# A change to a kernel

A Trainium2 kernel in Tile for eight cores. Each change is traced through the code before it is run; then its result is given, and at the end why.

## The inputs

From the reference program:

~~~python
D_MODEL = 1024
BATCH = 1
SEQ = 2048
DEPTH = 1
CHUNK = 64
N_MEM = 256
HEAD_DIM = 64
N_Q_HEADS = 8
N_KV_HEADS = 2
Q_PER_KV = N_Q_HEADS // N_KV_HEADS
WINDOW = 128
WINDOW_CHUNKS = WINDOW // CHUNK
ATTN_WIDTH = N_Q_HEADS * HEAD_DIM
KV_WIDTH = N_KV_HEADS * HEAD_DIM
POOL_WINDOWS = (2, 4, 8, 16)
POOL_GROUPS = len(POOL_WINDOWS)
POOL_WIDTH = D_MODEL // 2
POOL_GROUP_DIM = POOL_WIDTH // POOL_GROUPS
N_X_HEADS = 4
X_HEAD_DIM = D_MODEL // 8
X_WIDTH = N_X_HEADS * X_HEAD_DIM
N_BRANCHES = 3
IN_WIDTH = ATTN_WIDTH + 2 * KV_WIDTH + POOL_WIDTH + X_WIDTH
D_FF = 4 * D_MODEL
EPS = 1e-6
NEG_INF = -1e30
kernel_name = "gated_hybrid_window_pool_memory_block"
_drawn_inputs = setup_float32
def setup_float32(seed: int = 0) -> dict:
    key = jax.random.key(0)
    ks = jax.random.split(key, 20)
    f32 = jnp.float32
    def nrm(k, shape, fan_in):
        return jax.random.normal(k, shape, f32) * (fan_in ** -0.5)
    def gain(k, shape):
        return 1.0 + 0.02 * jax.random.normal(k, shape, f32)
    return {
        "x": jax.random.normal(ks[0], (BATCH, SEQ, D_MODEL), f32),
        "mem": jax.random.normal(ks[1], (BATCH, N_MEM, D_MODEL), f32),
        "norm_mix_g": gain(ks[2], (DEPTH, D_MODEL)),
        "norm_mem_g": gain(ks[3], (DEPTH, D_MODEL)),
        "w_in": nrm(ks[4], (DEPTH, D_MODEL, IN_WIDTH), D_MODEL),
        "attn_sinks": 0.5 * jax.random.normal(ks[5], (DEPTH, N_Q_HEADS), f32),
        "w_pool": nrm(ks[6], (DEPTH, POOL_GROUPS, POOL_GROUP_DIM, POOL_GROUP_DIM), POOL_GROUP_DIM),
        "pool_scale": gain(ks[7], (DEPTH, POOL_WIDTH)),
        "w_mem_kv": nrm(ks[8], (DEPTH, D_MODEL, 2 * X_WIDTH), D_MODEL),
        "w_branch_attn": nrm(ks[9], (DEPTH, ATTN_WIDTH, D_MODEL), ATTN_WIDTH),
        "w_branch_pool": nrm(ks[10], (DEPTH, POOL_WIDTH, D_MODEL), POOL_WIDTH),
        "w_branch_mem": nrm(ks[11], (DEPTH, X_WIDTH, D_MODEL), X_WIDTH),
        "w_gate": nrm(ks[12], (DEPTH, D_MODEL, N_BRANCHES * D_MODEL), D_MODEL),
        "b_gate": 0.02 * jax.random.normal(ks[13], (DEPTH, N_BRANCHES * D_MODEL), f32),
        "w_out": nrm(ks[14], (DEPTH, D_MODEL, D_MODEL), D_MODEL),
        "norm_mlp_g": gain(ks[15], (DEPTH, D_MODEL)),
        "w_up": nrm(ks[16], (DEPTH, D_MODEL, D_FF), D_MODEL),
        "w_down": nrm(ks[17], (DEPTH, D_FF, D_MODEL), D_FF),
        "norm_final_g": gain(ks[18], (D_MODEL,)),
    }
def setup_float32(seed=0):
    import zlib
    import numpy as np
    out = dict(_drawn_inputs(seed))
    spreads = {}
    factors = {'norm_mix_g': 5.168,
     'norm_mem_g': 8.0,
     'attn_sinks': 8.0,
     'pool_scale': 17.467,
     'b_gate': 8.0,
     'norm_mlp_g': 14.234,
     'norm_final_g': 8.449}
    for name, (base, spread) in spreads.items():
        noise = np.random.default_rng([zlib.crc32(name.encode()), seed]).standard_normal(out[name].shape)
        drawn = base * np.exp(spread * noise) if base else spread * noise
        out[name] = __import__('jax').numpy.asarray(drawn.astype(out[name].dtype))
    for name, factor in factors.items():
        out[name] = (out[name] * factor).astype(out[name].dtype)
    return out
def setup_inputs():
    return {k: jnp.asarray(v).astype(jnp.bfloat16) for k, v in setup_float32(0).items()}
~~~

## The kernel

This version passes the check below.

~~~python
import numpy as np
import concourse.bass as bass
import concourse.tile as tile
from concourse import mybir
F32 = mybir.dt.float32
BF = mybir.dt.bfloat16
AF = mybir.ActivationFunctionType
OP = mybir.AluOpType
AX = mybir.AxisListType
NCORE = 8
EPS = 1e-6
ALL = ("core_a", "core_b", "hbm")
def input_shard_spec():
    return {"w_mem_kv": (None, None, ALL)}
def _alibi_table():
    t = np.zeros((128, 2, 2, 128), np.float32)
    q = np.arange(64)[:, None]
    k = np.arange(128)[None, :]
    dist = np.abs(q + 64 - k).astype(np.float32)
    for g in range(2):
        for jp in range(2):
            for jj in range(2):
                head = g * 4 + jp * 2 + jj
                t[jj * 64:(jj + 1) * 64, g, jp, :] = -(2.0 ** -(head + 1)) * dist
    return t.reshape(128, 512)
def _core_table():
    t = np.zeros((NCORE, 128, 68), np.float32)
    for c in range(NCORE):
        t[c, :, 0] = 0.0 if c == 0 else 1.0
        t[c, :, 1] = -1e30 if c == 0 else 0.0
        t[c, :, 2] = -0.5
        for gi, w in enumerate((2, 4, 8, 16)):
            for j in range(16):
                cnt = min(w, c * 256 + j + 1)
                t[c, :, 4 + gi * 16 + j] = 1.0 / cnt
    return t
def kernel(tc, ins, outs):
    nc = tc.nc
    out = outs[0]
    x = ins["x"][0]
    mem = ins["mem"][0]
    pid = nc.sync.partition_id()
    alibi_d = nc.inline_tensor(_alibi_table(), name="alibi_tab")
    core_d = nc.inline_tensor(_core_table(), name="core_tab")
    ident_d = nc.inline_tensor(np.eye(128, dtype=np.float32), name="ident_tab")
    from contextlib import ExitStack
    with ExitStack() as es:
        cp = es.enter_context(tc.tile_pool(name="const", bufs=1))
        wp = es.enter_context(tc.tile_pool(name="w", bufs=8))
        ap_ = es.enter_context(tc.tile_pool(name="act", bufs=1))
        tp = es.enter_context(tc.tile_pool(name="tmp", bufs=3))
        ees = ExitStack()
        pp = es.enter_context(tc.tile_pool(name="ps", bufs=8, space=bass.MemoryType.PSUM))
        ep = ees.enter_context(tc.tile_pool(name="early", bufs=1))
        def psf():
            return pp.tile([128, 512], F32, name="ps", tag="ps")
        def psb():
            return pp.tile([128, 1024], BF, name="psb", tag="ps")
        xm = []
        core = cp.tile([128, 68], F32, name="core")
        for rb in range(2):
            t = ap_.tile([128, 1024], BF, name=f"xm{rb}")
            nc.sync.dma_start(out=t[:], in_=x[bass.ds(pid * 256 + rb * 128, 128), :])
            xm.append(t)
        xh = ep.tile([64, 1024], BF, name="xh")
        nc.sync.dma_start(out=xh[:], in_=x[bass.ds(((pid * 4 + 31) % 32) * 64, 64), :])
        nc.sync.dma_start(out=core[:], in_=core_d[bass.ds(pid, 1), :, :].rearrange("o p f -> (o p) f"))
        identf = cp.tile([128, 128], F32, name="identf")
        nc.scalar.dma_start(out=identf[:], in_=ident_d[:, :])
        vst = cp.tile([52, 128], BF, name="vst")
        for nm, r0, n in (("norm_mix_g", 0, 8), ("norm_mem_g", 8, 8), ("norm_mlp_g", 16, 8), ("b_gate", 24, 24), ("pool_scale", 48, 4)):
            nc.scalar.dma_start(out=vst[r0:r0 + n, :], in_=ins[nm].rearrange("o (k p) -> (o k) p", p=128))
        def wtile(src_ap, kk, cols):
            t = wp.tile([128, 8 * 512], BF, name="w", tag="w")
            v = t[:, :kk * cols].rearrange("p (k c) -> p k c", k=kk)
            nc.sync.dma_start(out=v, in_=src_ap.rearrange("(k p) c -> p k c", p=128))
            return v
        w_in = ins["w_in"][0]
        wkv = wtile(w_in[:, 512:768], 8, 256)
        wq = wtile(w_in[:, 0:512], 8, 512)
        memt = []
        for i in range(2):
            t = ep.tile([128, 1024], BF, name=f"mem{i}")
            nc.sync.dma_start(out=t[:], in_=mem[i * 128:(i + 1) * 128, :])
            memt.append(t)
        wmk = wtile(ins["w_mem_kv"][0], 8, 128)
        wu = wtile(w_in[:, 768:1280], 8, 512)
        wqx = wtile(w_in[:, 1280:1792], 8, 512)
        alibi = cp.tile([128, 512], F32, name="alibi")
        nc.scalar.dma_start(out=alibi[:], in_=alibi_d[:, :])
        sinkt = cp.tile([128, 4], BF, name="sinkt")
        sk = ins["attn_sinks"][0].rearrange("(a b) -> a b", b=2)
        for jj in range(2):
            src = sk[:, jj:jj + 1].rearrange("a b -> b a")
            nc.scalar.dma_start(out=sinkt[jj * 64:(jj + 1) * 64, :], in_=src.to_broadcast([64, 4]))
        wpool = cp.tile([128, 4, 128], BF, name="wpool")
        nc.scalar.dma_start(out=wpool[:], in_=ins["w_pool"][0].rearrange("g c d -> c g d"))
        gfin = cp.tile([128, 1024], BF, name="gfin")
        nc.scalar.dma_start(out=gfin[:], in_=ins["norm_final_g"].rearrange("(o d) -> o d", o=1).to_broadcast([128, 1024]))
        ident = cp.tile([128, 128], BF, name="ident")
        nc.vector.tensor_copy(ident[:], identf[:])
        vp = psb()
        nc.tensor.transpose(vp[:, :52], vst[:], ident[:52, :52])
        vec = cp.tile([128, 52], F32, name="vec")
        nc.vector.tensor_copy(vec[:], vp[:, :52])
        bgh = cp.tile([128, 24], F32, name="bgh")
        nc.vector.tensor_scalar(bgh[:], vec[:, 24:48], 0.5, None, OP.mult)
        g_mix, g_mem, g_mlp, pscale = vec[:, 0:8], vec[:, 8:16], vec[:, 16:24], vec[:, 48:52]
        mhalf = core[:, 2:3]
        def rstd_of(ss, rows, name, mask=None):
            v = tp.tile([128, 1], F32, name="rs_v", tag="rs_v")
            nc.vector.tensor_scalar(v[:rows, :], ss, 1.0 / 1024, EPS, OP.mult, OP.add)
            r = tp.tile([128, 1], F32, name="rs_r", tag="rs_r")
            nc.gpsimd.tensor_tensor(r[:rows, :], v[:rows, :], mhalf[:rows, :], OP.pow)
            if mask is not None:
                nc.vector.tensor_tensor(r[:rows, :], r[:rows, :], mask, OP.mult)
            return r
        def norm_T(src, rows, g, dst, mask=None):
            junk = tp.tile([128, 1024], BF, name="junk", tag="junk")
            ss = tp.tile([128, 1], F32, name="ss", tag="ss")
            nc.scalar.activation(junk[:rows, :], src, AF.Square, accum_out=ss[:rows, :])
            r = rstd_of(ss[:rows, :], rows, "r", mask)
            hn = tp.tile([128, 1024], BF, name="hn", tag="hn")
            nc.vector.tensor_scalar(hn[:rows, :], src, r[:rows, :], None, OP.mult)
            p = psb().rearrange("p (k r) -> p k r", k=8)
            for kt in range(8):
                nc.tensor.transpose(p[:, kt, :rows], hn[:rows, kt * 128:(kt + 1) * 128], ident[:rows, :rows])
            nc.vector.tensor_tensor(dst, p[:, :, :rows], g[:, :, None].to_broadcast([128, 8, rows]), OP.mult)
        hT = ap_.tile([128, 8, 320], BF, name="hT")
        norm_T(xm[0][:], 128, g_mix, hT[:, :, 64:192])
        norm_T(xm[1][:], 128, g_mix, hT[:, :, 192:320])
        norm_T(xh[:], 64, g_mix, hT[:, :, 0:64], mask=core[:64, 0:1])
        def mm8(ps, w, cols, rhs):
            for kt in range(8):
                nc.tensor.matmul(ps, w[:, kt, cols], rhs[:, kt, :], start=kt == 0, stop=kt == 7)
        kT = ep.tile([128, 320], BF, name="kT")
        vT = ep.tile([128, 320], BF, name="vT")
        for i, dst in enumerate((kT, vT)):
            p = psf()
            mm8(p[:, :320], wkv, slice(i * 128, (i + 1) * 128), hT)
            nc.scalar.copy(dst[:], p[:, :320])
        V = ep.tile([128, 4, 128], BF, name="V")
        p = psb()
        for n in range(4):
            nc.tensor.transpose(p[:, n * 128:(n + 1) * 128], vT[:, n * 64:n * 64 + 128], ident[:])
        nc.scalar.copy(V[:].rearrange("p n d -> p (n d)"), p[:, :512])
        hM = hT[:, :, 64:320]
        qT = ep.tile([128, 4, 4, 64], BF, name="qT")
        wqp = ep.tile([128, 4, 8, 128], BF, name="wqp")
        for g in range(2):
            for j in range(4):
                nc.any.tensor_copy(wqp[:, j, :, g * 64:(g + 1) * 64], wq[:, :, g * 256 + j * 64:g * 256 + (j + 1) * 64])
        for j in range(4):
            p = psf()
            for kt in range(8):
                nc.tensor.matmul(p[:, :256], wqp[:, j, kt, :], hM[:, kt, :], start=kt == 0, stop=kt == 7)
            nc.scalar.copy(qT[:, :, j, :], p[:, :256].rearrange("p (n q) -> p n q", n=4))
        memT = ep.tile([128, 8, 256], BF, name="memT")
        for i in range(2):
            norm_T(memt[i][:], 128, g_mem, memT[:, :, i * 128:(i + 1) * 128])
        mine = ep.tile([128, 256], BF, name="mine")
        p = psf()
        mm8(p[:, :256], wmk, slice(0, 128), memT)
        nc.vector.tensor_copy(mine[:], p[:, :256])
        mkv = ep.tile([128, 8, 256], BF, name="mkv")
        with tc.collective(replica_groups=[list(range(8))], shared_outs=[mkv[:]], sems=1) as cc:
            (recv,) = cc.sems
            cc.remote_dma_broadcast_einops(mkv[:], mine[:], remote_sem=recv, repeat="R p f -> S p R f")
            cc.wait_inc(recv, 16, acquire=[mkv[:]])
        uT = ep.tile([128, 4, 272], F32, name="uT")
        for gi in range(4):
            p = psf()
            mm8(p[:, :272], wu, slice(gi * 128, (gi + 1) * 128), hT[:, :, 48:320])
            nc.scalar.copy(uT[:, gi, :], p[:, :272])
        qxT = ep.tile([128, 4, 256], BF, name="qxT")
        for h in range(4):
            p = psf()
            mm8(p[:, :256], wqx, slice(h * 128, (h + 1) * 128), hM)
            nc.scalar.copy(qxT[:, h, :], p[:, :256])
        biasA = cp.tile([128, 2, 512], F32, name="biasA")
        al3 = alibi[:].rearrange("p (g f) -> p g f", g=2)
        for nn in range(2):
            nc.gpsimd.tensor_copy(biasA[:, :, nn * 256:(nn + 1) * 256], al3)
        bm = biasA[:].rearrange("p g (n j k) -> p g n j k", n=2, j=2)[:, :, 0, :, 0:64]
        for g in range(2):
            nc.vector.tensor_scalar(bm[:, g], bm[:, g], core[:, 1:2], None, OP.add)
        sinkb = cp.tile([128, 2, 2, 2], F32, name="sinkb")
        for nn in range(2):
            nc.vector.tensor_copy(sinkb[:, :, nn, :], sinkt[:].rearrange("p (g j) -> p g j", g=2))
        PT = ep.tile([128, 2, 4, 256], BF, name="PT")
        for npair in range(2):
            sps = [psf(), psf()]
            for nn in range(2):
                n = npair * 2 + nn
                for jp in range(2):
                    for g in range(2):
                        nc.tensor.matmul(
                            sps[g][:, (nn * 2 + jp) * 128:(nn * 2 + jp + 1) * 128],
                            qT[g * 64:(g + 1) * 64, n, 2 * jp:2 * jp + 2, :],
                            kT[g * 64:(g + 1) * 64, n * 64:n * 64 + 128], start=True, stop=True)
            for g in range(2):
                s = tp.tile([128, 512], F32, name="s", tag="s")
                if npair == 0:
                    in1 = biasA[:, g, :]
                    nc.vector.scalar_tensor_tensor(s[:], sps[g][:], 0.125, in1, OP.mult, OP.add)
                else:
                    in1 = al3[:, g, None, :].to_broadcast([128, 2, 256])
                    nc.vector.scalar_tensor_tensor(
                        s[:].rearrange("p (n f) -> p n f", n=2), sps[g][:].rearrange("p (n f) -> p n f", n=2),
                        0.125, in1, OP.mult, OP.add)
                s3 = s[:].rearrange("p (b k) -> p b k", b=4)
                mx = tp.tile([128, 4], F32, name="mx", tag="mx")
                nc.vector.tensor_reduce(mx[:], s3, AX.X, OP.max)
                skb = sinkb[:, g].rearrange("p n j -> p (n j)")
                nc.vector.tensor_tensor(mx[:], mx[:], skb, OP.max)
                nmx = tp.tile([128, 4], F32, name="nmx", tag="nmx")
                nc.vector.tensor_scalar(nmx[:], mx[:], -1.0, None, OP.mult)
                es_ = tp.tile([128, 4], F32, name="es_", tag="es_")
                nc.vector.tensor_tensor(es_[:], skb, mx[:], OP.subtract)
                nc.scalar.activation(es_[:], es_[:], AF.Exp)
                e = tp.tile([128, 512], F32, name="e", tag="e")
                sm = tp.tile([128, 4], F32, name="sm", tag="sm")
                for b in range(4):
                    nc.scalar.activation(e[:, b * 128:(b + 1) * 128], s3[:, b, :], AF.Exp, bias=nmx[:, b:b + 1], accum_out=sm[:, b:b + 1])
                nc.vector.tensor_tensor(sm[:], sm[:], es_[:], OP.add)
                nc.vector.reciprocal(sm[:], sm[:])
                pr = tp.tile([128, 512], BF, name="pr", tag="pr")
                nc.gpsimd.tensor_tensor(pr[:].rearrange("p (b k) -> p b k", b=4), e[:].rearrange("p (b k) -> p b k", b=4),
                                        sm[:, :, None].to_broadcast([128, 4, 128]), OP.mult)
                p = psb()
                for b in range(4):
                    nc.tensor.transpose(p[:, b * 128:(b + 1) * 128], pr[:, b * 128:(b + 1) * 128], ident[:])
                nc.vector.tensor_copy(PT[:, g, npair * 2:npair * 2 + 2, :].rearrange("p n f -> p (n f)"), p[:, :512])
        yaT = ep.tile([128, 4, 256], BF, name="yaT")
        for npair in range(2):
            p = psf()
            for nn in range(2):
                n = npair * 2 + nn
                for g in range(2):
                    nc.tensor.matmul(p[g * 64:(g + 1) * 64, nn * 256:(nn + 1) * 256], V[:, n, g * 64:(g + 1) * 64],
                                     PT[:, g, n, :], start=True, stop=True)
            for nn in range(2):
                n = npair * 2 + nn
                nc.vector.tensor_copy(yaT[:, :, n * 64:(n + 1) * 64], p[:, nn * 256:(nn + 1) * 256].rearrange("p (j q) -> p j q", j=4))
        ypT = ep.tile([128, 4, 256], BF, name="ypT")
        for gi in range(4):
            cur = uT[:, gi, :]
            w = 1
            for _ in range(gi + 1):
                nx = tp.tile([128, 272], F32, name="sw", tag="sw")
                lo = 2 * w - 1
                nc.gpsimd.tensor_tensor(nx[:, lo:], cur[:, lo:], cur[:, lo - w:272 - w], OP.add)
                cur = nx[:]
                w *= 2
            pl = tp.tile([128, 256], BF, name="pl", tag="pl")
            nc.vector.scalar_tensor_tensor(pl[:, 16:], cur[:, 32:272], 1.0 / w, uT[:, gi, 32:272], OP.mult, OP.subtract)
            fx = tp.tile([128, 16], F32, name="fx", tag="fx")
            nc.vector.tensor_tensor(fx[:], cur[:, 16:32], core[:, 4 + gi * 16:20 + gi * 16], OP.mult)
            nc.vector.tensor_tensor(pl[:, :16], fx[:], uT[:, gi, 16:32], OP.subtract)
            p = psf()
            nc.tensor.matmul(p[:, :256], wpool[:, gi, :], pl[:], start=True, stop=True)
            nc.scalar.activation(ypT[:, gi, :], p[:, :256], AF.Copy, scale=pscale[:, gi:gi + 1])
        mv = ep.tile([128, 2, 4, 128], BF, name="mv")
        for kb in range(2):
            p = psb()
            for h in range(4):
                nc.tensor.transpose(p[:, h * 128:(h + 1) * 128], mkv[:, 4 + h, kb * 128:(kb + 1) * 128], ident[:])
            nc.vector.tensor_copy(mv[:, kb].rearrange("p h d -> p (h d)"), p[:, :512])
        sc = 128.0 ** -0.5
        ymT = ep.tile([128, 4, 256], BF, name="ymT")
        for h in range(4):
            ps_ = psf()
            for qb in range(2):
                nc.tensor.matmul(ps_[:, qb * 256:(qb + 1) * 256], qxT[:, h, qb * 128:(qb + 1) * 128], mkv[:, h, :], start=True, stop=True)
            mx = tp.tile([128, 2], F32, name="mmx", tag="mmx")
            nc.vector.tensor_reduce(mx[:], ps_[:].rearrange("p (b k) -> p b k", b=2), AX.X, OP.max)
            nc.vector.tensor_scalar(mx[:], mx[:], -sc, None, OP.mult)
            e = tp.tile([128, 512], F32, name="e", tag="e")
            sm = tp.tile([128, 2], F32, name="msm", tag="msm")
            for qb in range(2):
                nc.scalar.activation(e[:, qb * 256:(qb + 1) * 256], ps_[:, qb * 256:(qb + 1) * 256], AF.Exp,
                                     bias=mx[:, qb:qb + 1], scale=sc, accum_out=sm[:, qb:qb + 1])
            nc.vector.reciprocal(sm[:], sm[:])
            pr = tp.tile([128, 512], BF, name="pr", tag="pr")
            for qb in range(2):
                nc.vector.tensor_scalar(pr[:, qb * 256:(qb + 1) * 256], e[:, qb * 256:(qb + 1) * 256], sm[:, qb:qb + 1], None, OP.mult)
            p = psb()
            p3 = p[:, :512].rearrange("p (k q) -> p k q", k=2)
            for kb in range(2):
                for qb in range(2):
                    nc.tensor.transpose(p3[:, kb, qb * 128:(qb + 1) * 128], pr[:, qb * 256 + kb * 128:qb * 256 + (kb + 1) * 128], ident[:])
            mpt = tp.tile([128, 512], BF, name="mpt", tag="mpt")
            nc.vector.tensor_copy(mpt[:], p[:, :512])
            p = psf()
            for kb in range(2):
                nc.tensor.matmul(p[:, :256], mv[:, kb, h, :], mpt[:, kb * 256:(kb + 1) * 256], start=kb == 0, stop=kb == 1)
            nc.scalar.copy(ymT[:, h, :], p[:, :256])
        w_gate = ins["w_gate"][0]
        wb_src = [ins["w_branch_attn"][0], ins["w_branch_pool"][0], ins["w_branch_mem"][0]]
        wg = {}
        for b in range(3):
            wg[b, 0] = wtile(w_gate[:, b * 1024:b * 1024 + 512], 8, 512)
        ta = wp.tile([128, 8 * 512], BF, name="w", tag="w")
        tav = ta[:].rearrange("p (k c) -> p k c", k=4)
        for g in range(2):
            nc.sync.dma_start(out=tav[g * 64:(g + 1) * 64], in_=wb_src[0][g * 256:(g + 1) * 256, :].rearrange("(j d) c -> d j c", d=64))
        wb = [tav, wtile(wb_src[1], 4, 1024), wtile(wb_src[2], 4, 1024)]
        for b in range(3):
            wg[b, 1] = wtile(w_gate[:, b * 1024 + 512:(b + 1) * 1024], 8, 512)
        ys = [yaT, ypT, ymT]
        mT = ap_.tile([128, 8, 256], BF, name="mT")
        for c in range(8):
            prods = []
            for b in range(3):
                p = psf()
                mm8(p[:, :256], wg[b, c // 4], slice((c % 4) * 128, (c % 4 + 1) * 128), hM)
                gt = tp.tile([128, 256], F32, name="gt", tag="gt", bufs=6)
                nc.scalar.activation(gt[:], p[:, :256], AF.Tanh, bias=bgh[:, b * 8 + c:b * 8 + c + 1], scale=0.5)
                p2 = psf()
                for kt in range(4):
                    nc.tensor.matmul(p2[:, :256], wb[b][:, kt, c * 128:(c + 1) * 128], ys[b][:, kt, :], start=kt == 0, stop=kt == 3)
                pd = tp.tile([128, 256], F32, name="pd", tag="pd", bufs=6)
                nc.vector.scalar_tensor_tensor(pd[:], gt[:], 1.0, p2[:, :256], OP.add, OP.mult)
                prods.append(pd)
            nc.gpsimd.tensor_tensor(prods[0][:], prods[0][:], prods[1][:], OP.add)
            nc.gpsimd.tensor_tensor(mT[:, c, :], prods[0][:], prods[2][:], OP.add)
        w_out = ins["w_out"][0]
        wo = [wtile(w_out[:, ch * 512:(ch + 1) * 512], 8, 512) for ch in range(2)]
        hmT = ap_.tile([128, 8, 256], BF, name="hmT")
        x2 = [ap_.tile([128, 1024], F32, name=f"x2_{rb}") for rb in range(2)]
        for rb in range(2):
            for ch in range(2):
                p = psf()
                for kt in range(8):
                    nc.tensor.matmul(p[:], mT[:, kt, rb * 128:(rb + 1) * 128], wo[ch][:, kt, :], start=kt == 0, stop=kt == 7)
                cs = slice(ch * 512, (ch + 1) * 512)
                nc.vector.scalar_tensor_tensor(x2[rb][:, cs], p[:], 0.5, xm[rb][:, cs], OP.mult, OP.add)
            norm_T(x2[rb][:], 128, g_mlp, hmT[:, :, rb * 128:(rb + 1) * 128])
        ees.close()
        lp = es.enter_context(tc.tile_pool(name="late", bufs=1, reuse_waits="tile"))
        w_up, w_down = ins["w_up"][0], ins["w_down"][0]
        upT = lp.tile([128, 32, 256], BF, name="upT")
        for fc in range(8):
            wu_ = wtile(w_up[:, fc * 512:(fc + 1) * 512], 8, 512)
            for fp in range(2):
                p = psf()
                for f in range(2):
                    mm8(p[:, f * 256:(f + 1) * 256], wu_, slice((fp * 2 + f) * 128, (fp * 2 + f + 1) * 128), hmT)
                r = tp.tile([128, 512], F32, name="r", tag="s")
                nc.vector.tensor_scalar(r[:], p[:], 0.0, None, OP.max)
                f0 = fc * 4 + fp * 2
                nc.scalar.activation(upT[:, f0:f0 + 2, :].rearrange("p f r -> p (f r)"), r[:], AF.Square)
        wd = [wtile(w_down[i * 512:(i + 1) * 512, :], 4, 1024) for i in range(8)]
        for rb in range(2):
            pd = [psf(), psf()]
            for f in range(32):
                for ch in range(2):
                    nc.tensor.matmul(pd[ch][:], upT[:, f, rb * 128:(rb + 1) * 128], wd[f // 4][:, f % 4, ch * 512:(ch + 1) * 512],
                                     start=f == 0, stop=f == 31)
            ss = tp.tile([128, 2], F32, name="ss2", tag="ss2")
            for ch in range(2):
                cs = slice(ch * 512, (ch + 1) * 512)
                nc.vector.tensor_tensor(x2[rb][:, cs], pd[ch][:], x2[rb][:, cs], OP.add)
                junk = tp.tile([128, 1024], BF, name="junk", tag="junk")
                nc.scalar.activation(junk[:, cs], x2[rb][:, cs], AF.Square, accum_out=ss[:, ch:ch + 1])
            nc.vector.tensor_tensor(ss[:, 0:1], ss[:, 0:1], ss[:, 1:2], OP.add)
            r = rstd_of(ss[:, 0:1], 128, "rf")
            o = ap_.tile([128, 1024], BF, name=f"o{rb}")
            nc.vector.scalar_tensor_tensor(o[:], x2[rb][:], r[:], gfin[:], OP.mult, OP.mult)
            every = lp.tile([128, 8, 1024], BF, name=f"every{rb}")
            with tc.collective(replica_groups=[list(range(8))], shared_outs=[every[:]], sems=1) as cc:
                (recv,) = cc.sems
                cc.remote_dma_broadcast_einops(every[:], o[:], remote_sem=recv, repeat="R p f -> S p R f")
                cc.wait_inc(recv, 16, acquire=[every[:]])
            nc.sync.dma_start(out=out[0].rearrange("(r b p) d -> b p r d", r=8, b=2)[rb], in_=every[:])
~~~

## The check

Each version is built for the chip and then run in the instruction-level simulator with its race detector on. The run must end, and the outputs must be finite and agree with the reference within bounds. A version can fail by a data race, a semaphore race, a deadlock, NaN or inf, wrong values, a read of memory that it has not written, or a refusal by the build. The simulator fills memory that was never written with NaN and refuses most reads of bytes that still belong to an earlier tile. Tile gives a tile its slot at its first write; tiles of one tag take their slots in the order in which the code first writes them, while other ready work may be reordered; a deadlock over slots is found when the kernel is built.

## Change 1, to the kernel above

~~~diff
--- before.py
+++ after.py
@@ -46,16 +46,16 @@
     from contextlib import ExitStack
     with ExitStack() as es:
         cp = es.enter_context(tc.tile_pool(name="const", bufs=1))
-        wp = es.enter_context(tc.tile_pool(name="w", bufs=8))
+        wp = es.enter_context(tc.tile_pool(name="w", bufs=10))
         ap_ = es.enter_context(tc.tile_pool(name="act", bufs=1))
-        tp = es.enter_context(tc.tile_pool(name="tmp", bufs=3))
+        tp = es.enter_context(tc.tile_pool(name="tmp", bufs=2))
         ees = ExitStack()
-        pp = es.enter_context(tc.tile_pool(name="ps", bufs=8, space=bass.MemoryType.PSUM))
+        pp = es.enter_context(tc.tile_pool(name="ps", bufs=2, space=bass.MemoryType.PSUM))
         ep = ees.enter_context(tc.tile_pool(name="early", bufs=1))
-        def psf():
-            return pp.tile([128, 512], F32, name="ps", tag="ps")
+        def psf(tag="mm"):
+            return pp.tile([128, 512], F32, name="ps_" + tag, tag=tag, bufs={"mm": 4, "at": 2, "tr": 2}[tag])
         def psb():
-            return pp.tile([128, 1024], BF, name="psb", tag="ps")
+            return pp.tile([128, 1024], BF, name="psb", tag="tr", bufs=2)
         xm = []
         core = cp.tile([128, 68], F32, name="core")
         for rb in range(2):
@@ -86,6 +86,19 @@
         wmk = wtile(ins["w_mem_kv"][0], 8, 128)
         wu = wtile(w_in[:, 768:1280], 8, 512)
         wqx = wtile(w_in[:, 1280:1792], 8, 512)
+        w_gate = ins["w_gate"][0]
+        wb_src = [ins["w_branch_attn"][0], ins["w_branch_pool"][0], ins["w_branch_mem"][0]]
+        wg = {}
+        for hf in range(2):
+            for b in range(3):
+                wg[b, hf] = wtile(w_gate[:, b * 1024 + hf * 512:b * 1024 + (hf + 1) * 512], 8, 512)
+        ta = wp.tile([128, 8 * 512], BF, name="w", tag="w")
+        tav = ta[:].rearrange("p (k c) -> p k c", k=4)
+        for g in range(2):
+            nc.sync.dma_start(out=tav[g * 64:(g + 1) * 64], in_=wb_src[0][g * 256:(g + 1) * 256, :].rearrange("(j d) c -> d j c", d=64))
+        wb = [tav, wtile(wb_src[1], 4, 1024), wtile(wb_src[2], 4, 1024)]
+        w_out = ins["w_out"][0]
+        wo = [wtile(w_out[:, ch * 512:(ch + 1) * 512], 8, 512) for ch in range(2)]
         alibi = cp.tile([128, 512], F32, name="alibi")
         nc.scalar.dma_start(out=alibi[:], in_=alibi_d[:, :])
         sinkt = cp.tile([128, 4], BF, name="sinkt")
@@ -146,7 +159,7 @@
         nc.scalar.copy(V[:].rearrange("p n d -> p (n d)"), p[:, :512])
         hM = hT[:, :, 64:320]
         qT = ep.tile([128, 4, 4, 64], BF, name="qT")
-        wqp = ep.tile([128, 4, 8, 128], BF, name="wqp")
+        wqp = wp.tile([128, 4, 8, 128], BF, name="w", tag="w")
         for g in range(2):
             for j in range(4):
                 nc.any.tensor_copy(wqp[:, j, :, g * 64:(g + 1) * 64], wq[:, :, g * 256 + j * 64:g * 256 + (j + 1) * 64])
@@ -189,7 +202,7 @@
             nc.vector.tensor_copy(sinkb[:, :, nn, :], sinkt[:].rearrange("p (g j) -> p g j", g=2))
         PT = ep.tile([128, 2, 4, 256], BF, name="PT")
         for npair in range(2):
-            sps = [psf(), psf()]
+            sps = [psf("at"), psf("at")]
             for nn in range(2):
                 n = npair * 2 + nn
                 for jp in range(2):
@@ -269,7 +282,7 @@
         sc = 128.0 ** -0.5
         ymT = ep.tile([128, 4, 256], BF, name="ymT")
         for h in range(4):
-            ps_ = psf()
+            ps_ = psf("at")
             for qb in range(2):
                 nc.tensor.matmul(ps_[:, qb * 256:(qb + 1) * 256], qxT[:, h, qb * 128:(qb + 1) * 128], mkv[:, h, :], start=True, stop=True)
             mx = tp.tile([128, 2], F32, name="mmx", tag="mmx")
@@ -295,37 +308,31 @@
             for kb in range(2):
                 nc.tensor.matmul(p[:, :256], mv[:, kb, h, :], mpt[:, kb * 256:(kb + 1) * 256], start=kb == 0, stop=kb == 1)
             nc.scalar.copy(ymT[:, h, :], p[:, :256])
-        w_gate = ins["w_gate"][0]
-        wb_src = [ins["w_branch_attn"][0], ins["w_branch_pool"][0], ins["w_branch_mem"][0]]
-        wg = {}
-        for b in range(3):
-            wg[b, 0] = wtile(w_gate[:, b * 1024:b * 1024 + 512], 8, 512)
-        ta = wp.tile([128, 8 * 512], BF, name="w", tag="w")
-        tav = ta[:].rearrange("p (k c) -> p k c", k=4)
-        for g in range(2):
-            nc.sync.dma_start(out=tav[g * 64:(g + 1) * 64], in_=wb_src[0][g * 256:(g + 1) * 256, :].rearrange("(j d) c -> d j c", d=64))
-        wb = [tav, wtile(wb_src[1], 4, 1024), wtile(wb_src[2], 4, 1024)]
-        for b in range(3):
-            wg[b, 1] = wtile(w_gate[:, b * 1024 + 512:(b + 1) * 1024], 8, 512)
         ys = [yaT, ypT, ymT]
         mT = ap_.tile([128, 8, 256], BF, name="mT")
-        for c in range(8):
+        gT = ep.tile([128, 24, 256], F32, name="gT")
+        for hf in range(2):
+            for b in range(3):
+                for cp2 in range(2):
+                    p = psf()
+                    for i in range(2):
+                        cc_ = cp2 * 2 + i
+                        mm8(p[:, i * 256:(i + 1) * 256], wg[b, hf], slice(cc_ * 128, (cc_ + 1) * 128), hM)
+                    for i in range(2):
+                        gi = b * 8 + hf * 4 + cp2 * 2 + i
+                        nc.scalar.activation(gT[:, gi, :], p[:, i * 256:(i + 1) * 256], AF.Tanh, bias=bgh[:, gi:gi + 1], scale=0.5)
+        for c in range(0, 8, 2):
             prods = []
             for b in range(3):
-                p = psf()
-                mm8(p[:, :256], wg[b, c // 4], slice((c % 4) * 128, (c % 4 + 1) * 128), hM)
-                gt = tp.tile([128, 256], F32, name="gt", tag="gt", bufs=6)
-                nc.scalar.activation(gt[:], p[:, :256], AF.Tanh, bias=bgh[:, b * 8 + c:b * 8 + c + 1], scale=0.5)
                 p2 = psf()
-                for kt in range(4):
-                    nc.tensor.matmul(p2[:, :256], wb[b][:, kt, c * 128:(c + 1) * 128], ys[b][:, kt, :], start=kt == 0, stop=kt == 3)
-                pd = tp.tile([128, 256], F32, name="pd", tag="pd", bufs=6)
-                nc.vector.scalar_tensor_tensor(pd[:], gt[:], 1.0, p2[:, :256], OP.add, OP.mult)
+                for i in range(2):
+                    for kt in range(4):
+                        nc.tensor.matmul(p2[:, i * 256:(i + 1) * 256], wb[b][:, kt, (c + i) * 128:(c + i + 1) * 128], ys[b][:, kt, :], start=kt == 0, stop=kt == 3)
+                pd = tp.tile([128, 512], F32, name="pd", tag="pd", bufs=4)
+                nc.vector.scalar_tensor_tensor(pd[:], gT[:, b * 8 + c:b * 8 + c + 2, :].rearrange("p c r -> p (c r)"), 1.0, p2[:], OP.add, OP.mult)
                 prods.append(pd)
             nc.gpsimd.tensor_tensor(prods[0][:], prods[0][:], prods[1][:], OP.add)
-            nc.gpsimd.tensor_tensor(mT[:, c, :], prods[0][:], prods[2][:], OP.add)
-        w_out = ins["w_out"][0]
-        wo = [wtile(w_out[:, ch * 512:(ch + 1) * 512], 8, 512) for ch in range(2)]
+            nc.gpsimd.tensor_tensor(mT[:, c:c + 2, :].rearrange("p c r -> p (c r)"), prods[0][:], prods[2][:], OP.add)
         hmT = ap_.tile([128, 8, 256], BF, name="hmT")
         x2 = [ap_.tile([128, 1024], F32, name=f"x2_{rb}") for rb in range(2)]
         for rb in range(2):
@@ -352,7 +359,7 @@
                 nc.scalar.activation(upT[:, f0:f0 + 2, :].rearrange("p f r -> p (f r)"), r[:], AF.Square)
         wd = [wtile(w_down[i * 512:(i + 1) * 512, :], 4, 1024) for i in range(8)]
         for rb in range(2):
-            pd = [psf(), psf()]
+            pd = [psf("at" if rb else "mm") for _ in range(2)]
             for f in range(32):
                 for ch in range(2):
                     nc.tensor.matmul(pd[ch][:], upT[:, f, rb * 128:(rb + 1) * 128], wd[f // 4][:, f % 4, ch * 512:(ch + 1) * 512],
@@ -367,7 +374,7 @@
             r = rstd_of(ss[:, 0:1], 128, "rf")
             o = ap_.tile([128, 1024], BF, name=f"o{rb}")
             nc.vector.scalar_tensor_tensor(o[:], x2[rb][:], r[:], gfin[:], OP.mult, OP.mult)
-            every = lp.tile([128, 8, 1024], BF, name=f"every{rb}")
+            every = lp.tile([128, 8, 1024], BF, name="every")
             with tc.collective(replica_groups=[list(range(8))], shared_outs=[every[:]], sems=1) as cc:
                 (recv,) = cc.sems
                 cc.remote_dma_broadcast_einops(every[:], o[:], remote_sem=recv, repeat="R p f -> S p R f")
~~~

### Trace

1. The diff, hunk by hunk.
- Pools: `w` goes from 8 to 10 slots. `tmp` goes from 3 to 2. PSUM tag `ps` (8 slots) becomes `mm` 4, `at` 2, `tr` 2, and `psb` uses `tr`.
- Weight loads: six `wg` tiles, `ta`, two `wb` and two `wo` move up behind `wqx`, all tag `w`.
- `wqp` moves from `early` to tag `w`.
- Scores `sps` and `ps_` use tag `at`.
- Gate block: new `gT` [128, 24, 256] F32 in `early`. `gt` goes. `pd` becomes [128, 512] F32 with 4 slots. The branch loop steps by 2.
- Down projection: `pd` comes from `mm`, then `at`.
- `every` has one name for both passes.

2. PSUM total. Tags `mm` 4, `at` 2 and `tr` 2 make 8 tiles of 2 KiB: 512 F32, or 1024 BF. That is 8 banks, exactly what a partition has. No call uses `psf("tr")`.

3. Does SBUF still hold everything? Growth is large (`w` +16 KiB, `gT` +24 KiB), so bytes per partition are added, small tiles taken at 32 bytes.
- `const`: core 288, identf 512, vst 256, alibi 2048, sinkt 32, wpool 1024, gfin 2048, ident 256, vec 224, bgh 96, biasA 4096, sinkb 32. Sum 10912.
- `w`: 10 × 8192 = 81920.
- `act`: xm 4096, hT 5120, mT 4096, hmT 4096, x2 8192, o 4096. Sum 29696.
- `tmp`, per slot: junk, hn, s, e at 2048 each is 8192. pr 1024, sw 1088, pl 512, fx 64 and mpt 1024 bring 11904. Ten small tags add 320, so 12224; twice that is 24448. `pd` adds 4 × 2048 = 8192. Sum 32640.
- `early`: xh 2048, mem 4096, kT and vT 1280, V 1024, qT 2048, memT 4096, mine 512, mkv 4096, uT 4352, qxT 2048, PT 4096, yaT, ypT, mv, ymT 8192. That is 37888. `gT` is 24 × 256 × 4 = 24576. Sum 62464.

Total: 10912 + 81920 + 29696 + 32640 + 62464 = 217632.

4. The limit. The Trainium skill's SBUF page gives 224 KiB active per partition, less a 16 KiB descriptor scratch: about 208 KiB, or 212992 bytes. The total is over by 4640 bytes. Padding is not the cause: dropping every small tile to its raw size saves well under 1 KiB.

5. Does the same count agree with the passing code? Its `const` is 10912, `w` 65536, `act` 29696. `tmp` is 3 × 12224 plus `gt` 6144 and old `pd` 6144, so 48960. `early` is 37888 plus `wqp` 8192, so 46080. The sum is 201184, which fits. Its `late` pool (upT 16384, two `every` at 16384) is 49152, giving 204256, which also fits. The count separates the two versions.

6. Can lifetimes shrink the new peak? `ees.close()` comes after the `x2` loop, so `gT` is held with all of `early`. The other four pools live in `es`. The single `every` lowers `late` to 32768, but the peak is in `early`, where that saving does not help.

7. Slots of tag `w`, taken in write order: wkv 1, wq 2, wmk 3, wu 4, wqx 5, wg[0..2,0] 6 to 8, wg[0,1] 9, wg[1,1] 10, wg[2,1] 11, ta 12, wb 13 and 14, wo 15 and 16, wqp 17. The first ten fill the slots. Tile 11 takes the slot of wkv, free after the kT and vT matmuls.

8. What frees a slot for tile 12, `ta`? The candidate wq is last read by `nc.any.tensor_copy(wqp[...], wq[...])`, which writes tile 17, behind tiles 12 to 16. The candidate wmk is read by `mm8(p[:, :256], wmk, ...)`, into an `mm` tile. The `mm` order is kT, vT, four qT tiles, then `mine`. The qT matmuls read `wqp`. So `mine`, and after it uT, qxT and the gate tiles, stand behind tile 17. Tile 12 waits for a release that waits for tile 17, and tile 17 comes after tile 12: a cycle over slots, on every schedule.

9. `at` order: two score tiles per npair, four `ps_`, then two for rb = 1. Each is evacuated by vector or scalar reads that need no later `at` tile. No cycle forms there.

10. Gate values. For hf = 0, b = 0, cp2 = 0, the halves of `p` give gi 0 and 1. For hf = 1, b = 2, cp2 = 1 they give gi 22 and 23. The branch loop reads rows b × 8 + c and the next, for c = 0, 2, 4, 6, so all 24 rows are written before their reads. Two `start` groups share a bank, but the first is finished before the second clears the bits, and clearing leaves the data. The PSUM rule on `first_mm` is met.

11. `mT[:, c:c + 2, :]` is 512 contiguous elements and matches `pd`. GpSimd reads only SBUF there, and the vector op has one PSUM input. Three live `pd` fit in four slots. In the second pass, `every` is written remotely after the first output DMA has released it on this core. Whether peers are held back as well depends on the collective helper, which is not printed.

12. Ranking. Both faults surface while the kernel is built. The `early` pool, with `gT` in it, must have room before its first tile `xh` is placed, which precedes the stall at tile 12. If the builder places pools only tile by tile, the cycle of step 8 is met first. The forecast is a refusal for lack of SBUF space, with the slot deadlock as the close second.

Verdict before the run: the build refuses it (chance of passing: 4 in 100).

### Result

The version was refused by the build.

~~~text
ValueError: Not enough space for pool "early" with 61 kb per partition, max_allocated=0 in MemoryType.SB. There was 56.3125 kb per partition left
Pool allocated at kernel.py:66
~~~

## Trying a fix

Step 3 found it: its 62464 bytes of "early" are the message's 61 kb, against 56.3125 kb (57664 bytes) left. One `w` slot, 8192 bytes, covers the missing 4800 and keeps `gT` F32. Step 8's cycle needs `wqp` written before the prefetched weights.

~~~diff
--- before.py
+++ after.py
@@ -47,5 +47,5 @@
     with ExitStack() as es:
         cp = es.enter_context(tc.tile_pool(name="const", bufs=1))
-        wp = es.enter_context(tc.tile_pool(name="w", bufs=10))
+        wp = es.enter_context(tc.tile_pool(name="w", bufs=9))
         ap_ = es.enter_context(tc.tile_pool(name="act", bufs=1))
         tp = es.enter_context(tc.tile_pool(name="tmp", bufs=2))
@@ -87,4 +87,8 @@
         wu = wtile(w_in[:, 768:1280], 8, 512)
         wqx = wtile(w_in[:, 1280:1792], 8, 512)
+        wqp = wp.tile([128, 4, 8, 128], BF, name="w", tag="w")
+        for g in range(2):
+            for j in range(4):
+                nc.any.tensor_copy(wqp[:, j, :, g * 64:(g + 1) * 64], wq[:, :, g * 256 + j * 64:g * 256 + (j + 1) * 64])
         w_gate = ins["w_gate"][0]
         wb_src = [ins["w_branch_attn"][0], ins["w_branch_pool"][0], ins["w_branch_mem"][0]]
@@ -160,8 +164,4 @@
         hM = hT[:, :, 64:320]
         qT = ep.tile([128, 4, 4, 64], BF, name="qT")
-        wqp = wp.tile([128, 4, 8, 128], BF, name="w", tag="w")
-        for g in range(2):
-            for j in range(4):
-                nc.any.tensor_copy(wqp[:, j, :, g * 64:(g + 1) * 64], wq[:, :, g * 256 + j * 64:g * 256 + (j + 1) * 64])
         for j in range(4):
             p = psf()
~~~

"early" gets 65856 bytes for 62464. `wqp` becomes `w` tile 6 and needs only wq. Nine slots hold tiles 1 to 9; wkv, wq, wqp, wmk, wu and wqx release room for 10 to 15, and the first-half gate weights for both `wo` tiles, so the cycle is gone. The eight `wd` tiles fit nine slots. The remaining risk is the shared `every`, whose second remote write rests on the collective holding peers back, and anything hidden behind the build refusal. Chance of passing: 83 in 100.

The patched version passed the check.

The run confirms that `early` fits beside nine `w` slots and that the tiles of tag `w` (17 up to the second `wo`, then eight `wu_` and eight `wd`) build without a deadlock. The shared `every` passed the detector too; no part was tested alone, and nothing ran on a chip. The patch removes the reported lack of space and the slot cycle that step 8 foresaw, and keeps `gT` in F32. It gives up one prefetch slot. Eight `w` slots with `wqp` back in `early` would also fit by count.

## Why change 1 failed

The rule comes from the build's message: a pool must fit whole in the space that the pools still open leave. `early` closes only at `ees.close()`, so `gT` is held beside `const`, `w`, `act` and `tmp`. Before the change there was no `gT` and `w` had eight slots.

The slot rule is the check's own: tiles of one tag are first written in code order, so no tile may wait for a release that needs a later one. Before the change `wqp` had its own place in `early`.

On a chip. The build refuses this version, so no program exists and nothing reaches a chip.

The trace in hindsight. The forecast was right, and steps 3 and 4 decided it. Step 4's "over by 4640 bytes" is false against the message: the pool is 4800 bytes over. The remaining 160 bytes are not explained by any printed line.

The result settles the doubt in step 12: the pool is refused as a whole, before any slot stall.

The slot cycle of step 8 was not run. It follows from the stated first-write order, with `wqp` as the seventeenth tile on ten slots. The patched version does not have it, since `wqp` is the sixth tile there. Step 11's doubt about peers rested on an unprinted helper; the patched version keeps the single `every` and passed with the race detector on.

To carry over. When a change adds or enlarges a tile in a pool, or raises a slot count, sum all pools live at the same time in bytes against the usable SBUF per partition. When a change moves first writes among tiles of one tag, or puts a tile under a shared tag, check which release each later tile waits for.
